# A change to a kernel

A Trainium2 kernel in raw Bass. Each change is traced through the code before it is run; then its result is given, and at the end why.

## The inputs

From the reference program:

~~~python
D_MODEL = 1024
BATCH = 1
SEQ = 256
DEPTH = 2
CHUNK = 64
N_MIXERS = 2
N_CONV_LAYERS = (DEPTH + 1) // 2
N_MLA_LAYERS = DEPTH // 2
D_FF = 2816
FFN_RES_WEIGHT = 0.5
CONV_WIDTH = 31
N_HEADS = 8
QK_NOPE = 128
QK_ROPE = 64
V_HEAD = 128
Q_LORA = 512
KV_LORA = 256
ROPE_THETA = 10000.0
Q_BLOCK = 128
RMS_EPS = 1e-6
POS_OFFSET_MAX = 65536
DEPTH_2 = 1
GRID_W = 64
CTX_LEN = 256
HG_HEADS = 4
HG_DK = 128
HG_DV = 128
HG_KEY = HG_HEADS * HG_DK
HG_VAL = HG_HEADS * HG_DV
HG_CHUNK = 64
ATT_HEADS = 8
ATT_KV_HEADS = 2
ATT_HEAD_DIM = 64
ATT_GROUPS = ATT_HEADS // ATT_KV_HEADS
ATT_Q = ATT_HEADS * ATT_HEAD_DIM
ATT_KV = ATT_KV_HEADS * ATT_HEAD_DIM
ROPE_AXIS_DIM = ATT_HEAD_DIM // 2
N_EXPERTS = 16
EC_CAPACITY_FACTOR = 2
EXPERT_FF = 1024
IN_SPLITS = (HG_KEY, HG_KEY, HG_KEY, HG_VAL, HG_VAL, ATT_Q, ATT_KV, ATT_KV, D_MODEL, D_MODEL)
IN_COLS = 3 * HG_KEY + 2 * HG_VAL + ATT_Q + 2 * ATT_KV + 2 * D_MODEL
N_MOD = 6
NORM_EPS = 1e-6
_drawn_inputs = setup_inputs
def setup_inputs(seed=0):
    out = dict(first_inputs(seed))
    for name, value in second_inputs(seed + 1).items():
        if name != "x":
            out[name + "_2"] = value
    return out
def setup_inputs(seed=0):
    import zlib
    import numpy as np
    out = dict(_drawn_inputs(seed))
    spreads = {}
    factors = {'ffn_norm1': 4.048,
     'mix_norm': 3.57,
     'ffn_norm2': 4.658,
     'conv_norm': 3.602,
     'mla_q_norm': 8.0,
     'mla_kv_norm': 8.0,
     'ctx_2': 4.542,
     'b_mod_2': 3.941,
     'norm2_g_2': 3.02,
     'hg_norm_g_2': 4.694,
     'q_norm_g_2': 8.0,
     'k_norm_g_2': 8.0}
    for name, (base, spread) in spreads.items():
        noise = np.random.default_rng([zlib.crc32(name.encode()), seed]).standard_normal(out[name].shape)
        drawn = base * np.exp(spread * noise) if base else spread * noise
        out[name] = __import__('jax').numpy.asarray(drawn.astype(out[name].dtype))
    for name, factor in factors.items():
        out[name] = (out[name] * factor).astype(out[name].dtype)
    return out
~~~

## The kernel

This version passes the check below. Parts that the changes do not touch are left out, as marked.

~~~python
from contextlib import ExitStack
import numpy as np
import concourse.bass as bass
from concourse import mybir
F32 = mybir.dt.float32
F32R = mybir.dt.float32r
I32 = mybir.dt.int32
U8 = mybir.dt.uint8
BF16 = mybir.dt.bfloat16
ALU = mybir.AluOpType
ACT = mybir.ActivationFunctionType
AX_X = mybir.AxisListType.X
P = 128
D = 1024
KD = D // P
T = 256
TT = T // P
# ... lines 18 to 20 left out
SLOT = 2048
FF_CHUNK = 256
FF_STEPS = FF // FF_CHUNK
CONV_W = 31
# ... lines 25 to 31 stand in the diff
N_MOD = 6
HG_HEADS = 4
ATT_HEADS, ATT_HD, ATT_KV = 8, 64, 2
ATT_SCALE = ATT_HD ** -0.5
EXPERTS, CAP, EFF = 16, 32, 1024
# ... lines 37 to 42 left out
FIRST = {}
_at = 0
for _name, _n in STREAM:
    FIRST[_name] = _at
# ... lines 47 to 53 left out
HALF_BUFS = 4
WARM_UP = 12
HALF = {}
for _name, _n in STREAM:
    if _name in SPLIT:
        for _s in range(_n):
# ... lines 60 to 71 stand in the diff
NORMED = ("mla_q", "mla_kv")
XN = {name: i + 1 for i, name in enumerate(NORMED)}
NORM_PIECES = {"conv_out": 0, "context": 4, "mla": 8, "tokens": 12}
SHIFTED = {"context": 0, "tokens": 4}
UPDATES = {0: 0, 1: 2, 2: 3, 3: 5}
MOD_CHUNKS, MOD_EARLY = 12, 6
# ... lines 78 to 90 left out
def constant_table():
    p = np.arange(P)
    parts = {
        "ident": np.eye(P),
# ... lines 95 to 100 stand in the diff
            if col % (2 * half) < half:
# ... lines 102 to 107 left out
    rows = np.repeat(np.arange(T // 64, dtype=np.float32), 64)
# ... lines 109 to 115 left out
    parts["axial_sin"] = np.sin(ang.astype(np.float64))
    parts["iota"] = np.tile(np.arange(1, CAP + 1), (P, 1))
    parts["group_sum"] = (p[:, None] % 32 == np.arange(EXPERTS)[None, :])
# ... lines 119 to 124 stand in the diff
        CONST[name] = (at, at + a.shape[1])
        at += a.shape[1]
    return np.concatenate([np.asarray(a, np.float64).astype(np.float32) for a in parts.values()], axis=1)
# ... lines 128 to 130 left out
    return np.ascontiguousarray(np.stack(m, axis=1).astype(np.int32))
# ... lines 132 to 139 left out
def build(nc, x, positions, ffn_norm1, ffn1_w1, ffn1_w3, ffn1_w2, mix_norm, ffn_norm2, ffn2_w1, ffn2_w3, ffn2_w2,
# ... lines 141 to 152 left out
    with ExitStack() as ctx:
        def sb(name, shape, dt=F32):
            return ctx.enter_context(nc.sbuf_tensor(name, shape, dt))
        sems = {}
        def sem(name):
            if name not in sems:
                sems[name] = ctx.enter_context(nc.semaphore(name))
            return sems[name]
        ps = ctx.enter_context(nc.psum_tensor("banks", [P, 8, 512], F32))
        def banks(first, n):
            return ps[:, first:first + n, :].rearrange("p b c -> p (b c)")
# ... lines 164 to 167 left out
        xn = sb("xn", [P, KD, 2 * T])
        squares = sb("squares", [P, KD, 2 * T])
        roots_at = -(-nc.sbuf_base // 32) * 32
        roots = sb("roots", [P, 4 * T])
        std, rstd = roots[:, 0:2 * T], roots[:, 2 * T:4 * T]
        consts = sb("consts", [P, CONSTANTS.shape[1]])
        mask = sb("mask", [P, len(LEVELS) + 1, P], U8)
        vec_a = sb("vec_a", [P, N_ROWS_A])
# ... lines 176 to 182 stand in the diff
        tok = sb("tok", [P, TT, D])
        gated = sb("gated", [P, 2, 2 * 512])
        silu_gate = gated[:, 0, :].rearrange("p (a c) -> p a c", a=2)
        hidden = gated[:, 1, :].rearrange("p (a b t) -> p a b t", a=2, b=2)
        small = sb("small", [P, 64])
        router = sb("router", [P, KD, EXPERTS])
        pos_i = sb("pos_i", [P, T], I32)
# ... lines 190 to 196 left out
        zero_w = sb("zero_w", [P, 512], BF16)
# ... lines 198 to 202 left out
        ARENA = 22088
        arena_at = -(-nc.sbuf_base // 32) * 32
        arena = sb("arena", [P, ARENA])
        LOW = (ARENA - HALF_BUFS * SLOT - 2 * KD * T - 8 * T) // 8 * 8
# ... lines 207 to 211 left out
        def const(name, rows=P):
            a, b = CONST[name]
            return consts[0:rows, a:b]
        ident, ones = const("ident"), const("ones")
        class Region:
            def __init__(self):
                self.at = 0
            def take(self, *shape, rows=P):
                n = int(np.prod(shape))
                view = arena[0:rows, self.at:self.at + n]
                self.at += n
                assert self.at <= ARENA, self.at
                names = [f"d{i}" for i in range(len(shape))]
                if len(shape) > 1:
                    sizes = dict(zip(names, shape))
                    view = view.rearrange(f"p ({' '.join(names)}) -> p {' '.join(names)}", **sizes)
                return view
        r0 = Region()
        rows_a, rows_b, rows_dw = r0.take(P, rows=N_ROWS_A), r0.take(P, rows=N_ROWS_B), r0.take(D, rows=CONV_W)
# ... lines 231 to 244 stand in the diff
        latent, latent_n = r2.take(6, T), r2.take(6, T)
        q_nope, k_nope = r2.take(MLA_HEADS, T), r2.take(MLA_HEADS, T)
        rope_in, o_mla = r2.take(5, T), r2.take(MLA_HEADS, T)
# ... lines 248 to 336 left out
        def wait_free(sp, n, more=0):
# ... lines 338 to 341 left out
        def wait_done(eng, n, more=0):
            if n in HALF:
                eng.wait_ge(half_done, HALF[n] + 2 + more)
            else:
                eng.wait_ge(slot_free, n + 1 + more)
# ... lines 347 to 377 left out
        block = ctx.enter_context(nc.Block())
        @block.sync
        def _(sp):
            def load(n, src, view, more=0):
                wait_free(sp, n, more)
                sp.dma_start(view, src).then_inc(slot_full[PLACE[n]], 16)
# ... lines 384 to 387 left out
            sp.dma_start(consts[:, a:b], constants[:, a:b]).then_inc(sem("ident_in"), 16)
# ... lines 389 to 392 left out
            def rows_in(names):
                for name, rows, row, a in names:
                    src = as_rows(a)
                    sp.dma_start(rows[row:row + src.shape[0], :], src
                                 ).then_inc(sem("first_gains_in" if row < ROWS_FIRST and rows is rows_a else "rows_in"), 16)
# ... lines 398 to 400 left out
            def small_inputs():
                rows_in(vectors[2:])
                sp.dma_start(rows_dw, conv_w_dw[0]).then_inc(sem("rows_in"), 16)
# ... lines 404 to 413 stand in the diff
                n0 = FIRST[f"ffn{f}"]
                w1, w3, w2 = w_ffn[f]
                def up(n, w, c, more):
                    wait_free(sp, n, more)
# ... lines 418 to 420 left out
                def down(n, c, more):
                    wait_free(sp, n, more)
# ... lines 423 to 433 left out
                if f == 0:
                    sp.dma_start(consts[:, P:], constants[:, P:]).then_inc(sem("consts_in"), 16)
# ... lines 436 to 451 left out
            for j in range(KD):
                cols(FIRST["pw1"] + j, conv_w_pw1[0], D * (j % 2) + 256 * (j // 2), 256, KD)
            def mod_chunk(c):
                for half in range(2):
# ... lines 456 to 463 stand in the diff
            ffn(2)
# ... lines 465 to 487 left out
            def tile_load(i):
                src = exp_tiles[i % 12 // 2][i // 12][:, i % 2 * SLOT:i % 2 * SLOT + SLOT]
                sp.dma_start(tiles[i % TILES], src).then_inc(tile_full(i), 16)
            def pair_load(i):
                sp.dma_start(pairs[i % TILES // 2], exp_tiles[i % 12 // 2][i // 12]).then_inc(tile_full(i), 16)
# ... lines 493 to 538 left out
            sp.wait_ge(sem("stored"), 16 * 2 * TT)
        @block.tensor
        def _(pe):
# ... lines 542 to 560 left out
            for k in range(KD):
# ... lines 562 to 568 left out
                if k == 1:
# ... lines 570 to 581 stand in the diff
            def ffn(f):
# ... lines 583 to 588 left out
                    last.then_inc(sem("sumsq_ready"), 1)
# ... lines 590 to 619 left out
                    pe.wait_ge(sem("consts_in"), 16)
# ... lines 621 to 626 left out
                pe.wait_ge(sem("std_ready"), NORM[f"ffn{f}"])
# ... lines 628 to 659 left out
            ffn(0)
# ... lines 661 to 667 stand in the diff
                    pe.wait_ge(sem("rows_in"), 16 * (len(ROWS_A) - 2 + len(ROWS_B) + 1))
                    pe.transpose(ps[:, 5, 0:N_ROWS_B], rows_b, ident[0:N_ROWS_B, 0:N_ROWS_B])
# ... lines 670 to 673 left out
                    last.then_inc(sem("pe_mark"), 1)
# ... lines 675 to 682 left out
            def turn_mod(c, rows, bank, column):
                pe.wait_ge(sem("mod_copied"), c + 1)
                for b in range(4):
# ... lines 686 to 725 stand in the diff
            sum_squares("mla", KD, T, 4)
            mod_product(6, cond_late, 5)
            turn_mod(6, mod_rows_late, 7, 0)
            for j in range(4):
                n = FIRST["mla_a"] + j
                wait_full(pe, n)
                if j < 3:
                    for o in range(2):
                        for k in range(KD):
                            if j == 0 and o == 0 and k % 2 == 0:
                                pe.wait_ge(sem("piece_normed"), NORM_PIECES["mla"] + k // 2 + 1)
# ... lines 737 to 749 left out
            pe.wait_ge(sem("xn_ready"), XN["mla_q"])
# ... lines 751 to 786 left out
            last.then_inc(sem("pe_mark"), 1)
# ... lines 788 to 845 left out
            def project(step):
# ... lines 847 to 864 left out
                if name == "i":
                    wait_rest(s, 1)
                    lo = w_rest[:, PLACE[n], :, :]
                    for t in range(4):
                        for k in range(KD):
                            tokens = slice(t * P, t * P + P)
# ... lines 871 to 877 left out
                rows = slice(0, 2 * T) if wide else slice(T, 2 * T)
# ... lines 879 to 890 left out
                    last.then_inc(sem("pe_mark"), 1)
# ... lines 892 to 901 left out
                    last.then_inc(sem("sumsq_ready"), 1)
                if step == ROUND_AT - 1:
                    pe.wait_ge(sem("std_ready"), NORM["final1"])
# ... lines 905 to 912 left out
            last.then_inc(sem("pe_mark"), 1)
# ... lines 914 to 920 left out
            last.then_inc(sem("pe_mark"), 1)
# ... lines 922 to 927 left out
            last.then_inc(sem("pe_mark"), 1)
            for t in range(4):
                last = pe.transpose(ps[:, 0, t * P:t * P + P], att_v[:, t, :], ident)
            last.then_inc(sem("pe_mark"), 1)
# ... lines 932 to 941 left out
            last.then_inc(sem("pe_mark"), 1)
# ... lines 943 to 950 left out
            last.then_inc(sem("pe_mark"), 1)
# ... lines 952 to 959 left out
            last.then_inc(sem("pe_mark"), 1)
            turn_mod(11, mod_rows_end, 6, 0)
# ... lines 962 to 968 stand in the diff
            last.then_inc(sem("pe_mark"), 1)
            pe.wait_ge(sem("hg_normed"), 1)
            pe.wait_ge(sem("proj_taken"), EARLY + 2)
            def att_scores(i):
                pair, t = i // TT, i % TT
                if i >= 2:
                    pe.wait_ge(sem("att_exp"), 2 * (i - 1))
                for half in range(2):
                    rows = slice(64 * half, 64 * half + 64)
# ... lines 978 to 989 left out
            def att_values(i):
                pair, t = i // TT, i % TT
# ... lines 992 to 1059 left out
            routed(4).then_inc(sem("pe_mark"), 1)
            for a in range(2):
                pe.wait_ge(sem("squares_ready"), SQ_ALL + 4 + a)
                last = row_sums(h_sq[:, 3, a, :], stop=(a == 1))
            last.then_inc(sem("pe_mark"), 1)
# ... lines 1065 to 1068 left out
            last.then_inc(sem("pe_mark"), 1)
# ... lines 1070 to 1073 left out
            last.then_inc(sem("pe_mark"), 1)
# ... lines 1075 to 1083 left out
            last.then_inc(sem("pe_mark"), 1)
            pe.wait_ge(sem("std_ready"), len(NORMS) + 1)
# ... lines 1086 to 1088 left out
            last.then_inc(sem("pe_mark"), 1)
# ... lines 1090 to 1093 left out
            last.then_inc(sem("pe_mark"), 1)
# ... lines 1095 to 1118 left out
            def take(i):
                pe.wait_ge(tile_full(i), tile_count(i))
                return tiles[i % TILES]
# ... lines 1122 to 1184 left out
        def _(act):
            fn = act.activation
            act.wait_ge(sem("gains_ready"), 1)
            def square(src, first, n):
                k_tiles = src.shape[1]
                fn(squares[:, first:first + k_tiles, 0:n], src, ACT.Square).then_inc(sem("squares_ready"), 1)
# ... lines 1191 to 1198 left out
                    last.then_inc(sem("squares_ready"), 1)
            def root(m, bank, dim, region=0, n=T, eps=eps_col):
                act.wait_ge(sem("sumsq_ready"), NORM[m])
                fn(std[:, region:region + n], ps[:, bank, 0:n], ACT.Sqrt, bias=eps[:, 0:1],
                   scale=1.0 / dim).then_inc(sem("std_ready"), 1)
# ... lines 1204 to 1211 left out
            def split_hi_slot(n, columns=True):
                for o in range(2):
                    split_hi(n, o, columns)
# ... lines 1215 to 1243 left out
            def ffn(f, gain):
# ... lines 1245 to 1250 left out
                def hidden_hi(c, more):
                    act.wait_ge(sem("hidden_ready"), steps + c + 1 + more)
                    fn(hid_split[:, c % 2, 0, :, :], hidden[:, c % 2, :, :], ACT.Copy).then_inc(sem("hid_hi"), 1)
# ... lines 1254 to 1281 left out
            start_products(FIRST["pw1"], gains("mix_norm", 0), 1, "conv_in", 4)
# ... lines 1283 to 1343 stand in the diff
            fn(lb_tmp[:, 0:2], lb_tmp[:, 0:2], ACT.Exp).then_inc(sem("floor_exp"), 1)
            split_hi_slot(FIRST["ffn1"])
# ... lines 1346 to 1365 left out
            for j in range(4):
# ... lines 1367 to 1369 left out
                fn(rope_in[:, j, :], ps[:, b + 1, 0:T], ACT.Copy).then_inc(sem("uq_taken"), 1)
# ... lines 1371 to 1377 left out
            def mla_exp(hd):
# ... lines 1379 to 1381 left out
                for t in range(TT):
                    a, b = (0, P) if t == 0 else (P, 3 * P)
                    fn(mla_p[:, hd % 3, a:b], ps[:, hd % 3, a:b], ACT.Exp, bias=mla_stat[:, 0, hd, t:t + 1],
                       scale=MLA_SCALE, accum_out=mla_stat[:, 1, hd, t:t + 1]).then_inc(sem("mla_exp"), 1)
# ... lines 1386 to 1398 left out
            act.wait_ge(sem("std_ready"), NORM["mla"])
# ... lines 1400 to 1425 left out
                    act.wait_ge(sem("pe_mark"), PE_MARK["ak_product"])
# ... lines 1427 to 1459 left out
                    fn(squares[:, :, T:2 * T], h[:, :, :], ACT.Square).then_inc(sem("squares_ready"), 1)
# ... lines 1461 to 1482 left out
            act.wait_ge(sem("pe_mark"), PE_MARK["key_dec_turned"])
            act.wait_ge(sem("round_ready"), ROUNDS)
            fn(key_dec_t.rearrange("p d s c -> p (d s c)"), banks(0, 4), ACT.Copy).then_inc(sem("key_dec_t_ready"), 1)
            act.wait_ge(sem("pe_mark"), PE_MARK["att_sumsq"])
# ... lines 1487 to 1489 left out
            act.wait_ge(sem("pe_mark"), PE_MARK["state_product"])
            fn(state0.rearrange("p d h v -> p (d h v)"), banks(2, 2), ACT.Copy).then_inc(sem("state_ready"), 1)
            act.wait_ge(sem("pe_mark"), PE_MARK["values_turned"])
# ... lines 1493 to 1497 left out
            act.wait_ge(sem("pe_mark"), PE_MARK["hg_out"])
            fn(o_sq.rearrange("p a t -> p (a t)"), banks(2, 2), ACT.Square).then_inc(sem("hg_sq_ready"), 1)
            mod_copy(11, mod_rows_end, 6)
            act.wait_ge(sem("pe_mark"), PE_MARK["hg_sumsq"])
# ... lines 1502 to 1506 left out
            act.wait_ge(sem("pe_mark"), PE_MARK["shift_routed"])
# ... lines 1508 to 1535 left out
                fn(h_sq[:, piece, :, :], h[:, 2 * piece:2 * piece + 2, :], ACT.Square).then_inc(sem("squares_ready"), 1)
            for a in range(2):
                act.wait_ge(sem("h_updated"), 4 * 7 + a)
                fn(h_sq[:, 3, a, :], h[:, KD - 2 + a, :], ACT.Square).then_inc(sem("squares_ready"), 1)
            act.wait_ge(sem("pe_mark"), PE_MARK["rows_summed"])
            fn(h_root.unsqueeze(2), ps[:, 5:7, 0:1], ACT.Sqrt, bias=eps_col[:, 0:1], scale=1.0 / D
               ).then_inc(sem("std_ready"), 1)
# ... lines 1543 to 1549 left out
            act.wait_ge(sem("pe_mark"), PE_MARK["gains_paired"])
            fn(pair_gain.rearrange("p a (j i) -> p a j i", i=4),
               ps[:, 7, 0:2 * KD].rearrange("p (i a j) -> p a j i", i=4, a=2), ACT.Copy)
            act.wait_ge(sem("pe_mark"), PE_MARK["gates_turned"])
# ... lines 1554 to 1556 left out
            def spread_of(e):
                act.wait_ge(sem("spread_turned"), e + 1)
                fn(spread_cur, ps[:, 7, T:2 * T], ACT.Copy).then_inc(sem("spread_cur_ready"), 1)
# ... lines 1560 to 1566 left out
            for e in range(EXPERTS):
# ... lines 1568 to 1571 left out
                fn(hid_t.rearrange("p (j i) s -> p i j s", i=4),
                   ps[:, 7, 0:256].rearrange("p (i j s) -> p i j s", i=4, j=2), ACT.Copy).then_inc(sem("hid_t_ready"), 1)
# ... lines 1574 to 1585 left out
            for t in range(TT):
                act.wait_ge(sem("moe_out"), t + 1)
                fn(xn_flat[:, t * D:t * D + D], banks(2 * t, 2), ACT.Square,
                   accum_out=small[:, 16 + t:17 + t]).then_inc(sem("row_sums"), 1)
# ... lines 1590 to 1605 stand in the diff
            def step(ins):
                ins.then_inc(sem("dve_step"), 1)
                steps[0] += 1
            def settle():
                dve.wait_ge(sem("dve_step"), steps[0])
# ... lines 1611 to 1616 stand in the diff
            dve.tensor_copy(vec_a[:, 0:ROWS_FIRST], ps[:, 5, 0:ROWS_FIRST]).then_inc(sem("gains_ready"), 1)
            def root(m, region=0):
                dve.wait_ge(sem("std_ready"), NORM[m])
                dve.reciprocal(rstd[:, region:region + T], std[:, region:region + T]).then_inc(sem("rstd_ready"), 1)
                dve.wait_ge(sem("rstd_ready"), NORM[m])
            def normed(m, dst, src, gain, region=0, rooted=False):
                if not rooted:
                    root(m, region)
                k_tiles = dst.shape[1]
# ... lines 1626 to 1673 left out
            def ffn(f, after_slot=None, after=None):
# ... lines 1675 to 1677 left out
                dve.wait_ge(sem("squares_ready"), SQ_BEFORE[f"ffn{f}"] + 1)
# ... lines 1679 to 1685 left out
                scale = rstd[:, 0:T].unsqueeze(1).to_broadcast([P, 2, T])
# ... lines 1687 to 1724 left out
            for piece in range(4):
                if piece == 2:
                    split_lo(FIRST["ffn0"], 0)
                dve.wait_ge(sem("x_hi"), X_BEFORE["ffn0"] + piece + 1)
# ... lines 1729 to 1738 left out
            split_lo_slot(FIRST["pw1"] + 1)
            root("conv_in")
# ... lines 1741 to 1774 stand in the diff
                            settle()
                            step(dve.tensor_scalar(acc, u, w_dw[:, j, 0:1], None, ALU.mult))
                            tap_done[j] = steps[0]
                            continue
                        dve.wait_ge(sem("dve_step"), tap_done[j])
                        ins = dve.scalar_tensor_tensor(acc, u, w_dw[:, j, w:w + 1], acc, ALU.mult, ALU.add)
                        if w < CONV_W - 1:
                            step(ins)
# ... lines 1783 to 1815 stand in the diff
            lg = vec_b[:, r:r + 16].rearrange("p (d l h) -> p l d h", d=2, l=2)
# ... lines 1817 to 1844 left out
            dve.wait_ge(sem("ctx_copied"), 1)
            normed("context", xn[:, :, 0:T], xn[:, :, 0:T], gain_mod[:, 1, :], region=T, rooted=True)
            split_lo_slot(FIRST["ffn1"])
            update(1.0, ("ffn1", gains("ffn_norm2", 0)), FIRST["pw2"], los_last=True)
# ... lines 1849 to 1855 stand in the diff
            settle()
# ... lines 1857 to 1883 left out
            dve.wait_ge(sem("pe_mark"), PE_MARK["rope_turned"])
# ... lines 1885 to 1887 left out
            for half in range(2):
                rows = slice(64 * half, 64 * half + 64)
# ... lines 1890 to 1950 left out
            dve.wait_ge(sem("squares_ready"), SQ_BEFORE["final1"] + 1)
# ... lines 1952 to 1956 left out
            root("final1", T)
            for k in range(KD):
# ... lines 1959 to 1971 stand in the diff
            for dr, (key, log) in enumerate(((key_f, log_f), (key_b, log_b))):
# ... lines 1973 to 1999 left out
            def decayed(r_):
# ... lines 2001 to 2012 left out
                kf_l, _ = halves(key_f[:, :, T:2 * T], h_)
                _, kb_r = halves(key_b[:, :, T:2 * T], h_)
# ... lines 2015 to 2071 left out
            dve.wait_ge(sem("pe_mark"), PE_MARK["att_turned"])
# ... lines 2073 to 2132 left out
                    dve.wait_ge(sem("squares_ready"), SQ_ALL + 2)
                    step(dve.tensor_tensor(h_sq[:, 0, :, :], h_sq[:, 0, :, :], h_sq[:, 1, :, :], ALU.add))
                    settle()
                    dve.wait_ge(sem("squares_ready"), SQ_ALL + 3)
                    dve.tensor_tensor(h_sq[:, 0, :, :], h_sq[:, 0, :, :], h_sq[:, 2, :, :], ALU.add
                                      ).then_inc(sem("squares_added"), 1)
            dve.wait_ge(sem("pe_mark"), PE_MARK["routed"])
            dve.tensor_copy(route, ps[:, 4, 0:T]).then_inc(sem("route_taken"), 1)
            dve.wait_ge(sem("std_ready"), len(NORMS) + 1)
            step(dve.reciprocal(h_rinv, h_root))
            dve.wait_ge(sem("pe_mark"), PE_MARK["scores_summed"])
# ... lines 2144 to 2155 left out
            dve.wait_ge(sem("pe_mark"), PE_MARK["aff_turned"])
# ... lines 2157 to 2171 left out
            dve.wait_ge(sem("pe_mark"), PE_MARK["slots_turned"])
# ... lines 2173 to 2226 left out
~~~

## The check

Each version is built for the chip and then run in the instruction-level simulator with its race detector on. The run must end, and the outputs must be finite and agree with the reference within bounds. A version can fail by a data race, a semaphore race, a deadlock, NaN or inf, wrong values, a read of memory that it has not written, or a refusal by the build. The simulator fills memory that was never written with NaN and refuses most reads of bytes that still belong to an earlier tile.

## Change 1, to the kernel above

~~~diff
--- before.py
+++ after.py
@@ -25,7 +25,7 @@
 MLA_HEADS, NOPE, ROPE, VH = 8, 128, 64, 128
 Q_LORA, KV_LORA = 512, 256
 UKV_KEYS, UKV_VALUES = (2, 0), ((4, 7), (5, 6))
-KEEP_WARM = 22
+KEEP_WARM = 4
 MLA_SCALE = (NOPE + ROPE) ** -0.5
 MASKED = -1e30
 CHUNK = 64
@@ -60,12 +60,12 @@
             HALF[FIRST[_name] + _s] = 2 * len(HALF)
 X_PIECES = {"ffn0": 4, "pw1": 4, "pw2": 4, "ffn1": 4, "ffn2": 4, "ffn3": 4}
 X_BEFORE = {name: sum(list(X_PIECES.values())[:i]) for i, name in enumerate(X_PIECES)}
-NORMS = ("ffn0", "conv_in", "context", "conv_out", "ffn1", "ffn2", "mla", "mla_q", "mla_kv", "ffn3", "tokens", "final1")
+NORMS = ("ffn0", "conv_in", "conv_out", "context", "ffn1", "ffn2", "mla", "mla_q", "mla_kv", "ffn3", "tokens", "final1")
 NORM = {name: i + 1 for i, name in enumerate(NORMS)}
 SQ_PIECES = {name: 4 if name in ("conv_out", "mla", "tokens") else 1 for name in NORMS}
 SQ_ALL = sum(SQ_PIECES.values())
 SQ_BEFORE = {name: sum(SQ_PIECES[m] for m in NORMS[:i]) for i, name in enumerate(NORMS)}
-PE_MARKS = ("first_gains_turned", "rows_turned", "ctx_turned", "rope_turned", "ak_product", "key_dec_turned",
+PE_MARKS = ("first_gains_turned", "rows_turned", "taps_summed_1", "taps_summed_2", "taps_summed_3", "ctx_turned", "rope_turned", "ak_product", "key_dec_turned",
             "att_sumsq", "state_product", "values_turned", "att_turned", "hg_out", "hg_sumsq", "shift_routed", "routed",
             "rows_summed", "scores_summed", "aff_turned", "gains_paired", "gates_turned", "slots_turned")
 PE_MARK = {name: i + 1 for i, name in enumerate(PE_MARKS)}
@@ -95,6 +95,7 @@
         "ones": np.ones((P, T)),
         "headsum": (p[:, None] // ATT_HD == p[None, :] // ATT_HD),
     }
+    quad = p[:, None] % 32 == np.arange(32)[None, :]
     def rotation(half):
         m = np.zeros((P, P))
         for col in range(P):
@@ -119,6 +120,7 @@
     parts["cond_sel"] = (p[:, None] % 32 == np.arange(2)[None, :])
     parts["mask_rows"] = (p[:, None] == 0) & (p[None, :] < CHUNK)
     parts["mask_cols"] = np.tile(np.where(p < CHUNK, 0.0, MASKED), (P, 1))
+    parts["quad"] = quad
     parts["inv_freq"] = (np.float64(10000.0) ** (-2.0 * (p % (ROPE // 2)) / ROPE))[:, None]
     at = 0
     for name, a in parts.items():
@@ -176,7 +178,8 @@
         vec_b = sb("vec_b", [P, N_ROWS_B])
         qk_gain = sb("qk_gain", [P, 2])
         w_dw_room = sb("w_dw_room", [P, KD * 32])
-        w_dw = w_dw_room[:, 0:KD * CONV_W].rearrange("p (k w) -> p k w", w=CONV_W)
+        w_dw = w_dw_room[:, 0:2 * CONV_W].rearrange("p (k w) -> p k w", w=CONV_W)
+        w_tap = w_dw_room[:, 64:256].rearrange("p (k g m) -> p k g m", g=4, m=8)
         cond_late = w_dw_room[:, :].rearrange("p (k c) -> p k c", c=32)
         mod = sb("mod", [P, N_MOD * KD, 2])
         gain_mod = sb("gain_mod", [P, 4, KD])
@@ -231,14 +234,27 @@
         mask_in = r0.take(len(LEVELS) + 1, P).bitcast(I32)
         r1 = Region()
         PAD = CONV_W - 1
-        conv_in, conv_acc, glu_sig = r1.take(KD, PAD + T), r1.take(KD, T), r1.take(2, 2 * T)
-        cond_pad, mod_rows = r1.take(KD, 32), r1.take(2, 512)
-        PE_TILES, DVE_TILES = (2, 4, 6), (0, 1, 3, 5, 7)
-        DIAGS = 16
-        TAP_BANK = {2: (7, 0), 4: (7, T), 6: (1, 0)}
-        TAPS = [(j, w) for j in PE_TILES for w in range(CONV_W)]
-        TAP_STEPS = (0, 16, 32, 47, CONV_W * 2, 78, len(TAPS))
-        diag = arena[:, ARENA - 16 * P:ARENA].rearrange("p (q c) -> p q c", c=P)
+        WIDE = T + CONV_W - 3
+        conv_in, glu_sig = r1.take(6, PAD + T + 1), r1.take(2, 2 * T)
+        shifted_1, shifted_2 = r1.take(2, 4, WIDE), r1.take(2, 4, WIDE)
+        cond_pad = r1.take(KD, 32)
+        mod_rows = gated[:, 0, :].rearrange("p (r c) -> p r c", r=2)
+        conv_acc = xn[:, :, T:2 * T]
+        CONV_PLACE = (0, 1, 2, 1)
+        def conv_pair(p):
+            return conv_in[:, 2 * CONV_PLACE[p]:2 * CONV_PLACE[p] + 2, :]
+        x_room = arena[:, LOW + HALF_BUFS * SLOT:LOW + HALF_BUFS * SLOT + 2 * KD * T]
+        shifted_3 = x_room[:, 0:8 * WIDE].rearrange("p (k g t) -> p k g t", k=2, g=4)
+        shifted = {1: shifted_1, 2: shifted_2, 3: shifted_3}
+        def tap_room(j):
+            if j in (2, 3):
+                room = arena[:, ARENA - 2048 + 1024 * (j - 2):ARENA - 2048 + 1024 * (j - 1)]
+            elif j in (4, 5):
+                return squares[:, 4 * (j - 4):4 * (j - 4) + 4, T:2 * T]
+            else:
+                room = x_room[:, 8 * WIDE:8 * WIDE + 1024] if j == 6 else gated[:, 1, :]
+            return room.rearrange("p (g n) -> p g n", g=4)
+        PAIR_BANK = {1: 7, 2: 0, 3: 7}
         mod_rows_late = tok[:, 0, :].rearrange("p (r c) -> p r c", r=2)
         assert max(r0.at, r1.at) <= LOW
         r2 = Region()
@@ -404,10 +420,10 @@
                 for j, g in enumerate((q_norm_g_2, k_norm_g_2)):
                     for half in range(2):
                         sp.dma_start(qk_gain[64 * half:64 * half + 64, j:j + 1], g.rearrange("a d -> d a")
-                                     ).then_inc(sem("gains_in"), 16)
-                sp.dma_start(mask_in, masks).then_inc(sem("masks_in"), 16)
-                sp.dma_start(router[:, :, :], w_router_2[0].rearrange("(k p) e -> p k e", p=P)).then_inc(sem("router_in"), 16)
-                sp.dma_start(pos_i[:, :], positions.partition_broadcast(P)).then_inc(sem("positions_in"), 16)
+                                     ).then_inc(sem("small_in"), 16)
+                sp.dma_start(mask_in, masks).then_inc(sem("small_in"), 16)
+                sp.dma_start(router[:, :, :], w_router_2[0].rearrange("(k p) e -> p k e", p=P)).then_inc(sem("small_in"), 16)
+                sp.dma_start(pos_i[:, :], positions.partition_broadcast(P)).then_inc(sem("small_in"), 16)
                 sp.wait_ge(sem("x_turned"), 4)
                 sp.dma_start(tok[:, :, :], ctx_2[0].rearrange("(t p) d -> p t d", p=P)).then_inc(sem("ctx_in"), 16)
             def ffn(f):
@@ -456,8 +472,17 @@
                     n = MOD_SLOT[c] + half
                     load(n, w_mod_2[0].rearrange("(k p) c -> p k c", p=P)[:, 4 * half:4 * half + 4, 512 * c:512 * c + 512],
                          slot(n).rearrange("p (k c) -> p k c", k=4))
+            def shift_pair(p):
+                sp.wait_ge(sem("glu_ready"), p + 1)
+                for first in range(4):
+                    for g in range(4):
+                        sp.dma_start(shifted[p][32 * first:32 * first + 32, :, g, :],
+                                     conv_pair(p)[32 * g:32 * g + 32, :, first:first + WIDE]
+                                     ).then_inc(sem(f"pair_shifted_{p}"), 16)
             for c in range(MOD_EARLY):
                 mod_chunk(c)
+                if c < 3:
+                    shift_pair(c + 1)
             for j in range(4):
                 cols(FIRST["pw2"] + j, conv_w_pw2[0], 256 * j, 256, KD)
             ffn(1)
@@ -570,12 +595,12 @@
                     pe.wait_ge(sem("first_gains_in"), 32)
                     pe.transpose(ps[:, 5, 0:ROWS_FIRST], rows_a[0:ROWS_FIRST, :], ident[0:ROWS_FIRST, 0:ROWS_FIRST]
                                  ).then_inc(sem("pe_mark"), 1)
-            def sum_squares(m, k_tiles, n, bank, first=0):
+            def sum_squares(m, k_tiles, n, bank, first=0, at=0):
                 per = k_tiles // SQ_PIECES[m]
                 for i in range(k_tiles):
                     if i % per == 0:
                         pe.wait_ge(sem("squares_ready"), SQ_BEFORE[m] + i // per + 1)
-                    last = mm(ps[:, bank, 0:n], ones[:, 0:P], squares[:, first + i, 0:n],
+                    last = mm(ps[:, bank, 0:n], ones[:, 0:P], squares[:, first + i, at:at + n],
                               start=(i == 0), stop=(i == k_tiles - 1))
                 last.then_inc(sem("sumsq_ready"), 1)
             x_in = xn[:, :, T:2 * T]
@@ -661,7 +686,7 @@
             for j in range(KD):
                 n = FIRST["pw1"] + j
                 if j >= 4 and j % 2 == 0:
-                    pe.wait_ge(sem("glu_ready"), j // 2 - 1)
+                    pe.wait_ge(sem("glu_scaled"), j // 2 - 1)
                 split_product(n, j % 4, first="pw1" if j == 0 else None)
                 if j == 0:
                     sum_squares("conv_in", KD, T, 4)
@@ -686,40 +711,53 @@
                     last = mm(ps[:, bank, column + 2 * b:column + 2 * b + 2], rows[:, c % 2, P * b:P * b + P],
                               const("cond_sel"), start=True, stop=True)
                 last.then_inc(sem("mod_turned"), 1)
-            def tap(q):
-                j, w = TAPS[q]
-                pe.wait_ge(sem("diag_ready"), q + 1)
-                if w == 0:
-                    pe.wait_ge(sem("glu_ready"), j // 2 + 1)
-                b, c = TAP_BANK[j]
-                mm(ps[:, b, c:c + T], diag[:, q % DIAGS, :], conv_in[:, j, w:w + T], start=(w == 0),
-                   stop=(w == CONV_W - 1)).then_inc(sem("diag_used"), 1)
-            pe.wait_ge(sem("cond_ready"), 1)
-            for c in range(MOD_EARLY):
+            def taps(pair):
+                pe.wait_ge(sem(f"pair_shifted_{pair}"), 16 * 16)
+                for a in range(2):
+                    j = 2 * pair + a
+                    pe.wait_ge(sem("taps_spread"), j - 1)
+                    for m in range(8):
+                        for g in range(4):
+                            last = mm(ps[32 * g:32 * g + 32, PAIR_BANK[pair], a * T:a * T + T],
+                                      tap_room(j)[:, g, 32 * m:32 * m + 32], shifted[pair][:, a, g, 4 * m:4 * m + T],
+                                      start=(m == 0), stop=(m == 7))
+                last.then_inc(sem("pe_mark"), 1)
+            def early_mod(c):
                 if c >= 2:
                     pe.wait_ge(sem("mod_copied"), c - 1)
                 mod_product(c, cond_pad, 5 + c % 2)
                 if c >= 1:
                     turn_mod(c - 1, mod_rows, 4, T + 8 * (c - 1))
-                for q in range(TAP_STEPS[c], TAP_STEPS[c + 1]):
-                    tap(q)
-                if c == 2:
-                    pe.wait_ge(sem("ctx_in"), 16)
-                    pe.wait_ge(sem("glu_ready"), KD // 2)
-                    for k in range(KD):
-                        for t in range(TT):
-                            last = pe.transpose(ps[:, k // 2, (k % 2) * T + t * P:(k % 2) * T + t * P + P],
-                                                tok[:, t, k * P:k * P + P], ident)
-                    last.then_inc(sem("pe_mark"), 1)
-                if c == 3:
-                    sum_squares("context", KD, T, 0)
-            turn_mod(MOD_EARLY - 1, mod_rows, 4, T + 8 * (MOD_EARLY - 1))
+            pe.wait_ge(sem("cond_ready"), 1)
+            pe.wait_ge(sem("glu_ready"), KD // 2)
+            early_mod(0)
+            taps(1)
+            early_mod(1)
+            taps(2)
+            early_mod(2)
+            pe.wait_ge(sem("taps_copied"), 1)
+            taps(3)
+            early_mod(3)
+            pe.wait_ge(sem("taps_copied"), 2)
+            pe.wait_ge(sem("ctx_in"), 16)
+            for k in range(KD):
+                for t in range(TT):
+                    last = pe.transpose(ps[:, k // 2, (k % 2) * T + t * P:(k % 2) * T + t * P + P],
+                                        tok[:, t, k * P:k * P + P], ident)
+            last.then_inc(sem("pe_mark"), 1)
+            early_mod(4)
             sum_squares("conv_out", KD, T, 4)
-            pe.wait_ge(sem("taps_copied"), 2)
+            early_mod(5)
+            sum_squares("context", KD, T, 0, at=T)
+            pe.wait_ge(sem("taps_copied"), 3)
             for _ in range(KEEP_WARM):
                 mm(banks(7, 1), zero_w[:, 0:P], zero_w[:, :], start=True, stop=True)
             for j in range(4):
+                if j == 0:
+                    pe.wait_ge(sem("std_ready"), NORM["context"])
                 split_product(FIRST["pw2"] + j, j, first="pw2" if j == 0 else None)
+                if j == 1:
+                    turn_mod(MOD_EARLY - 1, mod_rows, 4, T + 8 * (MOD_EARLY - 1))
             pe.wait_ge(sem("mod_ready"), 2)
             ffn(1)
             ffn(2)
@@ -962,7 +1000,7 @@
             pe.wait_ge(sem("mod_taken"), 7)
             project(EARLY + 1)
             pe.wait_ge(sem("att_ready"), 1)
-            pe.wait_ge(sem("router_in"), 16)
+            pe.wait_ge(sem("small_in"), 16 * 7)
             for k in range(KD):
                 last = mm(ps[:, 7, 0:EXPERTS], mod[:, 3 * KD + k, 0:1].to_broadcast([P, P]), router[:, k, :],
                           start=(k == 0), stop=(k == KD - 1))
@@ -1283,61 +1321,56 @@
             act.wait_ge(sem("vectors_ready"), 1)
             fn(cond_pad[:, :, 0:2], vec_b[:, 0:2 * KD].rearrange("p (c k) -> p k c", c=2), ACT.Silu
                ).then_inc(sem("cond_ready"), 1)
-            def diagonals(first, last):
-                for q in range(first, last):
-                    j, w = TAPS[q]
-                    if q >= DIAGS:
-                        act.wait_ge(sem("diag_used"), q - DIAGS + 1)
-                    fn(diag[:, q % DIAGS, :], ident, ACT.Copy, scale=w_dw[:, j, w:w + 1]).then_inc(sem("diag_ready"), 1)
+            rows = ps[:, 6, 2 * CONV_W:KD * CONV_W].rearrange("p (k w) -> p k w", w=CONV_W)
+            for first in range(4):
+                n = 8 if first < 3 else 7
+                for g in range(4):
+                    fn(w_tap[32 * first:32 * first + 32, :, g, 0:n],
+                              rows[32 * g:32 * g + 32, :, first:first + 4 * n - 3:4], ACT.Copy)
             for i in range(KD // 2):
-                if i >= 2:
-                    diagonals(DIAGS // 2 * (i - 2), DIAGS // 2 * (i - 1))
                 if i < KD // 2 - 1:
                     split_hi_slot(FIRST["pw1"] + 2 * i + 2)
                     split_hi_slot(FIRST["pw1"] + 2 * i + 3)
                 act.wait_ge(sem("glu_gate_scaled"), i + 1)
                 fn(glu_sig[:, i % 2, :], glu_sig[:, i % 2, :], ACT.Sigmoid).then_inc(sem("glu_sig_ready"), 1)
-            def take_taps(first, n):
-                act.wait_ge(sem("diag_used"), CONV_W * (first + n))
-                b, c = TAP_BANK[PE_TILES[first]]
-                fn(conv_acc[:, PE_TILES[first]:PE_TILES[first] + 2 * n - 1:2, :],
-                   ps[:, b, c:c + n * T].rearrange("p (a t) -> p a t", t=T), ACT.Copy).then_inc(sem("taps_copied"), n)
+            def take_taps(pair):
+                act.wait_ge(sem("pe_mark"), PE_MARK[f"taps_summed_{pair}"])
+                fn(conv_acc[:, 2 * pair:2 * pair + 2, :], ps[:, PAIR_BANK[pair], :].rearrange("p (a t) -> p a t", t=T),
+                   ACT.Copy).then_inc(sem("taps_copied"), 1)
             def mod_copy(c, rows, bank):
                 wait_done(act, MOD_SLOT[c] + 1)
                 if c >= 2:
                     act.wait_ge(sem("mod_turned"), c - 1)
                 fn(rows[:, c % 2, :], ps[:, bank, :], ACT.Copy).then_inc(sem("mod_copied"), 1)
-            for c in range(MOD_EARLY):
-                mod_copy(c, mod_rows, 5 + c % 2)
-                diagonals(min(TAP_STEPS[c] + DIAGS, len(TAPS)), min(TAP_STEPS[c + 1] + DIAGS, len(TAPS)))
-                if c == 3:
-                    take_taps(0, 2)
-                if c == 2:
-                    act.wait_ge(sem("pe_mark"), PE_MARK["ctx_turned"])
-                    fn(xn[:, :, 0:T], banks(0, 4).rearrange("p (k t) -> p k t", t=T), ACT.Copy).then_inc(sem("ctx_copied"), 1)
-                    square(banks(0, 4).rearrange("p (k t) -> p k t", t=T), 0, T)
-                if c == MOD_EARLY - 1:
-                    root("context", 0, D, region=T)
-                    act.wait_ge(sem("conv_done"), 2)
-                    square(conv_acc[:, 0:2, :], 0, T)
-                if c == MOD_EARLY - 2:
-                    split_hi_slot(FIRST["pw2"])
-                    split_hi_slot(FIRST["pw2"] + 1)
-            act.wait_ge(sem("conv_done"), 3)
-            act.wait_ge(sem("taps_copied"), 2)
-            square(conv_acc[:, 2:4, :], 2, T)
-            act.wait_ge(sem("conv_done"), 4)
-            square(conv_acc[:, 4:6, :], 4, T)
-            take_taps(2, 1)
-            act.wait_ge(sem("conv_done"), 5)
-            act.wait_ge(sem("taps_copied"), 3)
-            square(conv_acc[:, 6:8, :], 6, T)
+            def square_pair(pair):
+                if pair > 0:
+                    act.wait_ge(sem("taps_copied"), pair)
+                square(conv_acc[:, 2 * pair:2 * pair + 2, :], 2 * pair, T)
+            mod_copy(0, mod_rows, 5)
+            take_taps(1)
+            mod_copy(1, mod_rows, 6)
+            take_taps(2)
+            mod_copy(2, mod_rows, 5)
+            take_taps(3)
+            mod_copy(3, mod_rows, 6)
+            act.wait_ge(sem("conv_done"), 2)
+            for pair in range(4):
+                square_pair(pair)
+            act.wait_ge(sem("pe_mark"), PE_MARK["ctx_turned"])
+            ctx_rows = banks(0, 4).rearrange("p (k t) -> p k t", t=T)
+            fn(xn[:, :, 0:T], ctx_rows, ACT.Copy).then_inc(sem("ctx_copied"), 1)
+            mod_copy(4, mod_rows, 5)
+            fn(squares[:, :, T:2 * T], ctx_rows, ACT.Square).then_inc(sem("squares_ready"), 1)
+            split_hi_slot(FIRST["pw2"])
             root("conv_out", 4, D)
             for g in range(4):
                 act.wait_ge(sem("piece_normed"), NORM_PIECES["conv_out"] + g + 1)
                 x_g = x_in[:, 2 * g:2 * g + 2, :]
                 fn(x_split[:, 0, 2 * g:2 * g + 2, :], x_g, ACT.Silu)
                 fn(x_g, x_g, ACT.Silu).then_inc(sem("x_hi"), 1)
+            root("context", 0, D, region=T)
+            split_hi_slot(FIRST["pw2"] + 1)
+            mod_copy(5, mod_rows, 6)
             split_hi_slot(FIRST["pw2"] + 2)
             split_hi_slot(FIRST["pw2"] + 3)
             act.wait_ge(sem("floor_logits"), 1)
@@ -1590,16 +1623,6 @@
                 act.wait_ge(sem("row_sums"), t + 1)
                 fn(small[:, 18 + t:19 + t], small[:, 16 + t:17 + t], ACT.Sqrt, bias=eps_col[:, 0:1], scale=1.0 / D
                    ).then_inc(sem("row_roots"), 1)
-        @block.gpsimd
-        def _(pool):
-            def scale_gate(i):
-                pool.wait_ge(sem("glu_sig_ready"), i + 1)
-                sig = glu_sig[:, i % 2, :].rearrange("p (a t) -> p a t", t=T)
-                pool.tensor_tensor(sig, sig, rstd[:, 0:T].unsqueeze(1).to_broadcast([P, 2, T]), ALU.mult
-                                   ).then_inc(sem("glu_gate_ready"), 1)
-            pool.wait_ge(sem("vectors_ready"), 1)
-            for i in range(KD // 2):
-                scale_gate(i)
         @block.vector
         def _(dve):
             steps = [0]
@@ -1611,6 +1634,7 @@
             x_in = xn[:, :, T:2 * T]
             dve.memset(zero_w[:, :], 0.0).then_inc(sem("zero_set"), 1)
             dve.memset(cond_pad, 0.0)
+            dve.memset(w_dw_room[:, :], 0.0)
             dve.memset(eps_col[:, :], EPS)
             dve.memset(eps_sq, EPS * EPS)
             dve.wait_ge(sem("pe_mark"), PE_MARK["first_gains_turned"])
@@ -1741,34 +1765,48 @@
             dve.wait_ge(sem("pe_mark"), PE_MARK["rows_turned"])
             step(dve.tensor_copy(vec_b[:, :], ps[:, 5, 0:N_ROWS_B]))
             step(dve.tensor_copy(vec_a[:, ROWS_FIRST:N_ROWS_A], ps[:, 5, N_ROWS_B + ROWS_FIRST:N_ROWS_B + N_ROWS_A]))
-            dve.tensor_copy(w_dw_room[:, 0:KD * CONV_W], ps[:, 6, 0:KD * CONV_W]
+            dve.tensor_copy(w_dw_room[:, 0:2 * CONV_W], ps[:, 6, 0:2 * CONV_W]
                             ).then_inc(sem("vectors_ready"), 1)
-            dve.wait_ge(sem("masks_in"), 16)
+            dve.wait_ge(sem("small_in"), 16 * 7)
             step(dve.tensor_copy(mask[:, :, :], mask_in))
             settle()
             step(dve.memset(conv_in[:, :, 0:PAD], 0.0))
+            step(dve.memset(conv_in[:, :, PAD + T:PAD + T + 1], 0.0))
             split_lo_slot(FIRST["pw1"] + 2)
             split_lo_slot(FIRST["pw1"] + 3)
             tap_done = {}
+            def glu_scale(pair):
+                wait_done(dve, FIRST["pw1"] + 2 * pair + 1)
+                scale = rstd[:, 0:T].unsqueeze(1).to_broadcast([P, 2, T])
+                dve.tensor_tensor(glu_sig[:, pair % 2, :].rearrange("p (a t) -> p a t", t=T),
+                                  ps[:, (2 * pair + 1) % 4, :].rearrange("p (a t) -> p a t", t=T), scale, ALU.mult
+                                  ).then_inc(sem("glu_gate_scaled"), 1)
+                if pair == 3:
+                    dve.wait_ge(sem("pair_shifted_1"), 16 * 16)
+                dve.tensor_tensor(conv_pair(pair)[:, :, PAD:PAD + T],
+                                  ps[:, (2 * pair) % 4, :].rearrange("p (a t) -> p a t", t=T), scale, ALU.mult
+                                  ).then_inc(sem("glu_scaled"), 1)
             def glu(pair):
-                dve.wait_ge(sem("glu_gate_ready"), pair + 1)
-                dve.tensor_tensor(conv_in[:, 2 * pair:2 * pair + 2, PAD:PAD + T],
-                                  ps[:, (2 * pair) % 4, :].rearrange("p (a t) -> p a t", t=T),
-                                  glu_sig[:, pair % 2, :].rearrange("p (a t) -> p a t", t=T), ALU.mult
+                dve.wait_ge(sem("glu_scaled"), pair + 1)
+                dve.wait_ge(sem("glu_sig_ready"), pair + 1)
+                u = conv_pair(pair)[:, :, PAD:PAD + T]
+                dve.tensor_tensor(u, u, glu_sig[:, pair % 2, :].rearrange("p (a t) -> p a t", t=T), ALU.mult
                                   ).then_inc(sem("glu_ready"), 1)
-            def glu_gate(pair):
-                wait_done(dve, FIRST["pw1"] + 2 * pair + 1)
-                dve.tensor_tensor(glu_sig[:, pair % 2, :].rearrange("p (a t) -> p a t", t=T),
-                                  ps[:, (2 * pair + 1) % 4, :].rearrange("p (a t) -> p a t", t=T),
-                                  rstd[:, 0:T].unsqueeze(1).to_broadcast([P, 2, T]), ALU.mult
-                                  ).then_inc(sem("glu_gate_scaled"), 1)
+            def spread_taps(j):
+                if j == 2:
+                    dve.wait_ge(sem("consts_in"), 16)
+                    dve.wait_ge(sem("glu_sig_ready"), 1)
+                dve.tensor_tensor(tap_room(j).rearrange("p g (m c) -> p g m c", c=32),
+                                  const("quad").unsqueeze(1).unsqueeze(1).to_broadcast([P, 4, 8, 32]),
+                                  w_tap[:, j - 2].unsqueeze(3).to_broadcast([P, 4, 8, 32]), ALU.mult
+                                  ).then_inc(sem("taps_spread"), 1)
             def taps(*runs):
                 for i in range(max(last - first for j, first, last in runs)):
                     for j, first, last in runs:
                         w = first + i
                         if w >= last:
                             continue
-                        u, acc = conv_in[:, j, w:w + T], conv_acc[:, j, :]
+                        u, acc = conv_pair(0)[:, j, w:w + T], conv_acc[:, j, :]
                         if w == 0:
                             dve.wait_ge(sem("vectors_ready"), 1)
                             dve.wait_ge(sem("glu_ready"), j // 2 + 1)
@@ -1783,33 +1821,37 @@
                             tap_done[j] = steps[0]
                         else:
                             ins.then_inc(sem("conv_done"), 1)
-            glu_gate(0)
+            glu_scale(0)
             split_lo_slot(FIRST["pw1"] + 4)
             glu(0)
             taps((0, 0, 4), (1, 0, 4))
             split_lo_slot(FIRST["pw1"] + 5)
-            glu_gate(1)
-            taps((0, 4, 8), (1, 4, 8))
+            glu_scale(1)
+            taps((0, 4, 6), (1, 4, 6))
             glu(1)
+            spread_taps(2)
+            spread_taps(3)
             split_lo_slot(FIRST["pw1"] + 6)
-            taps((0, 8, 12), (1, 8, 12))
+            taps((0, 6, 9), (1, 6, 9))
             split_lo_slot(FIRST["pw1"] + 7)
-            glu_gate(2)
-            taps((0, 12, 17), (1, 12, 17))
+            spread_taps(4)
+            glu_scale(2)
+            taps((0, 9, 11), (1, 9, 11))
             glu(2)
-            taps((0, 17, 24), (1, 17, 24))
-            glu_gate(3)
-            taps((0, 24, CONV_W), (1, 24, CONV_W), (3, 0, 6))
+            spread_taps(5)
+            taps((0, 11, 16), (1, 11, 16))
+            glu_scale(3)
+            taps((0, 16, 18), (1, 16, 18))
             glu(3)
-            taps((3, 6, CONV_W), (5, 0, 20))
-            taps((5, 20, CONV_W), (7, 0, 12))
-            taps((7, 12, CONV_W))
-            root("context", T)
+            spread_taps(6)
+            spread_taps(7)
+            taps((0, 18, CONV_W), (1, 18, CONV_W))
             split_lo_slot(FIRST["pw2"])
-            dve.wait_ge(sem("taps_copied"), len(PE_TILES))
+            dve.wait_ge(sem("taps_copied"), 3)
             normed("conv_out", x_in, conv_acc, gains("conv_norm"))
             x_lo("pw2")
             split_lo_slot(FIRST["pw2"] + 1)
+            root("context", T)
             split_lo_slot(FIRST["pw2"] + 2)
             split_lo_slot(FIRST["pw2"] + 3)
             r = ROWS_B["hg_lb_logits_2"]
@@ -1849,7 +1891,7 @@
             ffn(1, after_slot=FIRST["ffn2"], after=("ffn2", gains("ffn_norm1", 1)))
             ffn(2)
             step(dve.tensor_tensor(gain_mod[:, 0, :], gain_mod[:, 0, :], gains("final_norm"), ALU.mult))
-            dve.wait_ge(sem("positions_in"), 16)
+            dve.wait_ge(sem("small_in"), 16 * 7)
             step(dve.tensor_copy(pos_f, pos_i[:, :]))
             settle()
             step(dve.tensor_scalar(ang, pos_f, const("inv_freq"), None, ALU.mult))
@@ -1959,13 +2001,13 @@
                 step(dve.scalar_tensor_tensor(h[:, k, :], h[:, k, :], gains("final_norm")[:, k:k + 1], rstd[:, T:2 * T],
                                               ALU.mult, ALU.mult))
             dve.tensor_copy(gain_mod[:, 3, :], mod[:, 3 * KD:4 * KD, 0]).then_inc(sem("mod_taken"), 1)
-            dve.wait_ge(sem("router_in"), 16)
+            dve.wait_ge(sem("small_in"), 16 * 7)
             step(dve.memset(router_g[:, :, EXPERTS:], 0.0))
             dve.wait_ge(sem("mod_ready"), 3)
             dve.tensor_tensor(router_g[:, :, 0:EXPERTS], router[:, :, :],
                               gain_mod[:, 2, :].unsqueeze(2).to_broadcast([P, KD, EXPERTS]), ALU.mult
                               ).then_inc(sem("mod_ready"), 1)
-            dve.wait_ge(sem("gains_in"), 64)
+            dve.wait_ge(sem("small_in"), 16 * 7)
             step(dve.tensor_scalar(qk_gain[:, 0:1], qk_gain[:, 0:1], ATT_SCALE, None, ALU.mult))
             step(dve.memset(pre_x[:, :, :, 0:1], 0.0))
             step(dve.memset(pre_c[:, :, :, 0:1], 0.0))
~~~

### Trace

1. The hunks, in order.
- `KEEP_WARM` 22 to 4 (bank 7).
- `NORMS` swaps `conv_out` and `context`; `PE_MARKS` gains three `taps_summed` marks.
- New constant `quad`, [128, 32].
- `w_dw` shrinks to 2 tiles; `w_tap` takes columns 64:256 of `w_dw_room`.
- New layout: `conv_in` (6, 287), `shifted_1..3`, `tap_room`, `mod_rows` in `gated[:, 0]`, `conv_acc` in `xn[:, :, T:2T]`, banks 7, 0, 7.
- Four DMA semaphores merge into `small_in`.
- `shift_pair`: 16 DMAs per pair on `pair_shifted_p`.
- `sum_squares` gains `at`; pw1 waits on `glu_scaled`.
- PE: `taps`, `early_mod`, new order on banks 0 to 7.
- ACT: `w_tap` copies from bank 6, `take_taps`, new order of squares and roots.
- The GpSimd block goes, with its waits on `glu_sig_ready` and `vectors_ready`.
- DVE: memsets, `glu_scale`, `glu`, `spread_taps`, moved `root("context", T)`, `small_in` waits.

2. Space. `r1`: 6·287 = 1722, +1024 = 2746, +2·8·284 = 7290, +256 = 7546. `LOW` = 22088 − 8192 − 4096 − 2048 = 7752, so the assert holds. `x_room` is 15944:20040; `shifted_3` takes 2272 of it and room 6 ends at 3296 of 4096. Rooms 2 and 3 are 20040:22088. No two overlap.

3. `small_in`: 4 gain DMAs, masks, router, positions make 7, so 112. Every printed wait asks `16 * 7`, the full count. `pair_shifted_p` gets 16 DMAs and is waited at 256, also full.

4. Tap arithmetic. `rows` is 186 columns, 6 by 31. Slices: first=0 gives 0..28 (8), first=2 gives 2..30 (8), first=3 gives 3..27 (7). So `w_tap[32·first+c, k, g, m]` is tap 4m+first of channel 32g+c; the missing tap 31 stays at the `memset(w_dw_room, 0.0)`. The DMA reads up to column 3+284 = 287; column 286 is zeroed by the new memset. The matmul reads up to 28+256 = 284 = `WIDE`. Its output [c, t] sums w·u[32g+c, 4m+first+t], which is the convolution.

5. Legality and accumulation. Outputs start at partitions 0, 32, 64, 96 with K = 128, column tiles of one row tile. The Trainium skill, "PSUM — Partial Sum Buffer", states that groups in different quadrants of a bank are independent, so the four interleaved g groups keep their bits. The a=1 `start` clears only bits, after a=0 has stopped. ACT copies and the [P, 4, 8, 32] DVE product touch SBUF and PSUM only.

6. First writers. `shifted[p]` is covered on all 128 partitions and 4 g by its DMAs; each `tap_room(j)` is written whole by `spread_taps(j)`, and PE waits `taps_spread >= j - 1` (j=2: 1, j=7: 6). `w_tap` is read after `glu_sig_ready >= 1`, raised by a later instruction on ACT's FIFO queue. Bank 6 is rewritten by `early_mod(1)`, behind `glu_ready >= 4`, which follows those copies.

7. Reuse. Pair 3 shares place 1; `glu_scale(3)` waits `pair_shifted_1` at 256 before writing it. `shifted_3` and room 6 are written after `glu_ready` 4 or `glu(3)`, behind `wait_done(pw1 + 7)`. The definition of `x_split` is left out. ACT rewrites `squares[:, :, T:2T]` after `ctx_turned`, which PE raises after `taps(2)`. The in-place `normed("conv_out", ...)` runs behind `std_ready`, hence after the squares.

8. Counters. `squares_ready`: four `square_pair`, then context. `sumsq_ready`, `std_ready`, `rstd_ready`: `conv_out`, then `context`. `pe_mark`: taps 1, 2, 3, then `ctx_turned`. All follow the new tuples. The scaling done by GpSimd moves into `glu_scale`, and `glu` now waits `glu_sig_ready` itself.

9. Cycle? `glu_scale(3)` needs `shift_pair(1)`, issued after `mod_chunk(0)`; pw1 products need `glu_scaled` up to 2 only (j=6: 6//2 − 1), so their slots free. pw2 j=0 waits `std_ready` 4, whose root needs the context sum issued earlier on PE. `turn_mod(5)` waits `mod_copied` 6, which needs `mod_turned` 4, raised in `early_mod(4)`. The printed waits form no loop; `wait_free` is left out.

10. Banks 0 to 3 and 7. `taps(2)` writes bank 0 after `glu_ready` 4. `taps(3)` waits `taps_copied` 1, the transposes wait 2, the warm-up waits 3. The context sum in bank 0 waits `squares_ready` from the last ACT read of `ctx_rows`; pw2 j=0 waits for the context root. Each reuse has its wait.

11. Bank 4. PE order: `early_mod(4)`, `sum_squares("conv_out", KD, T, 4)` raising `sumsq_ready` to 3, then `early_mod(5)`. That call waits `mod_copied >= 4`, runs `mod_product(5, cond_pad, 6)`, then `turn_mod(4, mod_rows, 4, T + 32)`, which waits `mod_copied >= 5` and writes `ps[:, 4, 288:296]` on all partitions. ACT order: `mod_copy(4, ...)` raising `mod_copied` to 5, the context squares, `split_hi_slot(FIRST["pw2"])`, then `root("conv_out", 4, D)`, which waits `sumsq_ready >= 3` and reads `ps[:, 4, 0:256]`. Does anything order that read against the write? `mod_copied` 5 is raised before the root, so it tells PE nothing about it. PE's next `std_ready` wait comes later, in the pw2 loop. ACT's next `mod_turned` wait is in `mod_copy(5)`, after the root, and asks only 4. The body of `mod_product` is left out; it runs before `turn_mod(4)` and no printed ACT signal between root and it is waited by PE. Before the change the last `turn_mod` came ahead of the `conv_out` sum, so `sumsq_ready` covered it. The Trainium skill, "PSUM — Partial Sum Buffer", states that two engines on one bank and quadrant collide even at disjoint columns. The PE write and the ACT read of bank 4 are unordered.

12. The moved `turn_mod(5)` writes bank 4 after `std_ready >= 4`, hence after both roots; that one is guarded.

13. Weighing. Space, counts, arithmetic and waits hold in steps 2 to 10 and 12. Step 11 leaves one pair with no ordering on any schedule; both are released by the end of the `conv_out` sum. The columns are disjoint, so the values could survive if only bytes were compared, which leaves some chance of a pass. The forecast is a reported bank conflict on bank 4 between `turn_mod(4)` and `root("conv_out")`.

Verdict before the run: it fails with a data race (chance of passing: 24 in 100).

### Result

The version failed with a data race.

~~~text
PsumBankConflict: PSUM bank conflict (core 0): Activation READ(banks) and the earlier PE WRITE(banks) both use PSUM bank 4, partitions 0-31, and nothing orders them: the earlier instruction is PE instruction #2304 and engine Activation is only synchronized with PE instructions through #2293.
Prior Instruction I-2079 :  PE Matmult out=[dt.float32@banks_set+2340:[[4096, 128], [1, 2]]] in=[dt.float32@consts_set+1328:[[1619, 128], [1, 2]], dt.float32@gated_set+256:[[2048, 128], [1, 128]]] start_tensor_calc=True stop_tensor_calc=True tile_size=(128, 128) tile_position=(0, 0) 
Current Instruction I-8311 : ACT Activation wait:S[sumsq_ready]>=3 out=[dt.float32@roots_set:[[1024, 128], [1, 256]]] in=[dt.float32@banks_set+2048:[[4096, 128], [1, 256]], dt.float32@eps_col_set:[[1, 128], [1, 1]], 0.0009765625, 0] func=ActivationFunctionType.Sqrt  update:S[std_ready]++1
~~~

## Trying a fix

Step 11 found it: PE #2304 is `turn_mod(4)`, whose output 2340 is column 292 of bank 4 (288 + 4, so b = 2). ACT's `root("conv_out", 4, D)` reads 2048 onward with `sumsq_ready>=3`; PE needs `std_ready` 3 before writing.

~~~diff
--- before.py
+++ after.py
@@ -728,4 +728,6 @@
                 mod_product(c, cond_pad, 5 + c % 2)
                 if c >= 1:
+                    if c == MOD_EARLY - 1:
+                        pe.wait_ge(sem("std_ready"), NORM["conv_out"])
                     turn_mod(c - 1, mod_rows, 4, T + 8 * (c - 1))
             pe.wait_ge(sem("cond_ready"), 1)
~~~

The root itself raises `std_ready` to 3, so its read of bank 4 ends before `turn_mod(4)` writes. The wait stands after `mod_product(5, cond_pad, 6)`, and the slot of the pw2 load that ACT's `split_hi_slot` needs before the root is then likely free; no printed wait closes a loop. No count or space changes. The remaining risk is a later fault in the reordered context or pw2 work, which the stopped run never reached. Chance of passing: 72 in 100.

The patched version passed the check.

The run confirms that `std_ready` at `NORM["conv_out"]` closes the pair and that no second fault fails the check; it was not run on a chip. The patch cures the fault. It also puts the context sum behind ACT's root, an order which that sum in bank 0 does not need. `turn_mod(4)` could instead stand beside `turn_mod(5)` in the pw2 loop; that placement was not run. The pass shows that the added wait ends in the simulator; why the slot is free by then lies in the left-out `wait_free`.

## Why change 1 failed

The deciding rule is in the Trainium skill, "PSUM — Partial Sum Buffer": two engines must be ordered per bank and quadrant, even at disjoint columns.

By that page, an overlap on a chip raises `PSUM_COLLISION` (status 1004) and can corrupt the read, here `std`; whether the two overlap in time is not run.

The trace in hindsight. Step 11 decided it and named both sides of the pair. The result settles step 13's doubt about disjoint columns: the check goes by bank and partitions, not bytes. It also shows that the left-out bodies of `mod_product` and `split_hi` do not order the pair. Step 7 rested on the unprinted `x_split`, step 9 on the unprinted `wait_free`. The patched version keeps the lines of both steps and passed, so neither gap led to a fault in the simulator.

To carry over. When a change reorders PE work, list each matmul issued after the increment that releases an ACT or DVE access of PSUM, and check that waits order it against that access whenever it writes the same bank and quadrant, disjoint columns included. The same rule holds for ACT against DVE.
